# A change to a kernel

A Trainium2 kernel in raw Bass. Each change is traced through the code before it is run; then its result is given, and at the end why.

## The inputs

From the reference program:

~~~python
D_MODEL = 1024
BATCH = 1
SEQ = 256
DEPTH = 2
DEC_BATCH = 8
DEC_SEQ = 16
PAST_LEN = 128
CHUNK = 64
N_META = 16
MIX_WIDTH = D_MODEL
ATTN_WIDTH = MIX_WIDTH // 2
POOL_WIDTH = MIX_WIDTH - ATTN_WIDTH
HEAD_DIM = 64
N_HEADS = ATTN_WIDTH // (2 * HEAD_DIM)
POOL_WINDOWS = (2, 4, 8, 16)
N_POOL_GROUPS = len(POOL_WINDOWS)
POOL_GROUP_WIDTH = POOL_WIDTH // N_POOL_GROUPS
POOL_STATE = max(POOL_WINDOWS) - 1
IN_COLS = 3 * ATTN_WIDTH + POOL_WIDTH
N_EXPERTS = 16
N_EXPERT_GROUPS = 4
EXPERTS_PER_GROUP = N_EXPERTS // N_EXPERT_GROUPS
TOP_K = 2
D_EXPERT = D_MODEL // 2
Q_BLOCK = 128
ALPHA = (2 * DEPTH) ** 0.25
BETA = (8 * DEPTH) ** -0.25
LN_EPS = 1e-5
kernel_name = 'hybrid_stream_diffattn_pool_grouped_moe'
_drawn_inputs = setup_inputs
def setup_inputs(seed: int = 0) -> dict:
    key = jax.random.key(seed)
    ks = jax.random.split(key, 24)
    f32 = jnp.float32
    def nrm(k, shape, scale):
        return jax.random.normal(k, shape, f32) * scale
    v_col_scale = jnp.ones((IN_COLS,), f32).at[2 * ATTN_WIDTH:3 * ATTN_WIDTH].set(BETA)
    return {
        'x_prompt': nrm(ks[0], (BATCH, SEQ, D_MODEL), 1.0),
        'x_sample': nrm(ks[1], (DEC_BATCH, DEC_SEQ, D_MODEL), 1.0),
        'cache_k': nrm(ks[2], (DEPTH, DEC_BATCH, PAST_LEN, N_HEADS, 2 * HEAD_DIM), 1.0),
        'cache_v': nrm(ks[3], (DEPTH, DEC_BATCH, PAST_LEN, N_HEADS, 2 * HEAD_DIM), BETA),
        'state_pool': nrm(ks[4], (DEPTH, DEC_BATCH, POOL_STATE, POOL_WIDTH), 1.0),
        'meta_tokens': nrm(ks[5], (N_META, D_MODEL), 1.0),
        'ln_in_g': 1.0 + nrm(ks[6], (D_MODEL,), 0.05),
        'ln_in_b': nrm(ks[7], (D_MODEL,), 0.02),
        'w_in': nrm(ks[8], (DEPTH, D_MODEL, IN_COLS), D_MODEL ** -0.5) * v_col_scale,
        'lambda_qk': nrm(ks[9], (DEPTH, 4, HEAD_DIM), 0.1),
        'subln_w': 1.0 + nrm(ks[10], (DEPTH, 2 * HEAD_DIM), 0.05),
        'w_pool': nrm(ks[11], (DEPTH, N_POOL_GROUPS, POOL_GROUP_WIDTH, POOL_GROUP_WIDTH), POOL_GROUP_WIDTH ** -0.5),
        'pool_scale': 1.0 + nrm(ks[12], (DEPTH, POOL_WIDTH), 0.1),
        'w_out': nrm(ks[13], (DEPTH, MIX_WIDTH, D_MODEL), MIX_WIDTH ** -0.5 * BETA),
        'ln1_g': 1.0 + nrm(ks[14], (DEPTH, D_MODEL), 0.05),
        'ln1_b': nrm(ks[15], (DEPTH, D_MODEL), 0.02),
        'router_w': nrm(ks[16], (D_MODEL, N_EXPERTS), D_MODEL ** -0.5),
        'router_b': nrm(ks[17], (N_EXPERTS,), 0.01),
        'w_gate': nrm(ks[18], (DEPTH, N_EXPERTS, D_MODEL, D_EXPERT), D_MODEL ** -0.5),
        'w_up': nrm(ks[19], (DEPTH, N_EXPERTS, D_MODEL, D_EXPERT), D_MODEL ** -0.5),
        'w_down': nrm(ks[20], (DEPTH, N_EXPERTS, D_EXPERT, D_MODEL), D_EXPERT ** -0.5 * BETA),
        'ln2_g': 1.0 + nrm(ks[21], (DEPTH, D_MODEL), 0.05),
        'ln2_b': nrm(ks[22], (DEPTH, D_MODEL), 0.02),
    }
def setup_inputs(seed=0):
    import zlib
    import numpy as np
    out = dict(_drawn_inputs(seed))
    spreads = {}
    factors = {}
    for name, (base, spread) in spreads.items():
        noise = np.random.default_rng([zlib.crc32(name.encode()), seed]).standard_normal(out[name].shape)
        drawn = base * np.exp(spread * noise) if base else spread * noise
        out[name] = __import__('jax').numpy.asarray(drawn.astype(out[name].dtype))
    for name, factor in factors.items():
        out[name] = (out[name] * factor).astype(out[name].dtype)
    return out
~~~

## The kernel

This version passes the check below. Parts that the changes do not touch are left out, as marked.

~~~python
from contextlib import ExitStack
import numpy as np
import concourse.bass as bass
from concourse import mybir
F32 = mybir.dt.float32
F32R = mybir.dt.float32r
I32 = mybir.dt.int32
U32 = mybir.dt.uint32
ALU = mybir.AluOpType
ACT = mybir.ActivationFunctionType
X = mybir.AxisListType.X
DEPTH, D, NMETA, SEQ, DB, DS, PAST = 2, 1024, 16, 256, 8, 16, 128
P = 128
KT = D // P
# ... lines 15 to 17 left out
WIDE = NTOK + 2
TC = [16, 144, 272, 0]
TN = [128, 128, 128, 16]
# ... lines 21 to 127 left out
def program(nc, t, o):
    ctx = ExitStack()
    with ctx:
# ... lines 131 to 137 left out
        def sem(name):
            return ctx.enter_context(nc.semaphore(name))
        PS = ctx.enter_context(nc.psum_tensor("PS", [P, 8, 512], F32))
        ring = sb("ring", [P, SLOTS, CH])
        H = sb("H", [P, 4, D])
        FT = sb("FT", [P, KT, WIDE])
        QK = sb("QK", [P, 2 * HEADS * NTOK])
        CT = sb("CT", [P, C_END - 0])
        M = sb("M", [P, 7216])
# ... lines 147 to 204 left out
        xg = [M[:, 1024 * i:1024 * i + 1024] for i in range(2)]
# ... lines 206 to 212 left out
        FTlo = rounded("FTlo", "FT", 0, KT * WIDE)[:, :].rearrange("p (k n) -> p k n", k=KT)
        diag = [N[:, 1536 + 128 * i:1664 + 128 * i] for i in range(4)]
        wo_hi = [rounded(f"wo_hi{i}", "ring", s * CH, CH)[:, :].rearrange("p (k n) -> p k n", k=KT)
                 for i, s in enumerate((1, 4))]
        XOq = rounded("XOq", "QK", 0, 2 * NTOK)[:, :].rearrange("p (k n) -> p k n", k=2)
        XOhi = rounded("XOhi", "FT", 0, KT * WIDE)[:, :].rearrange("p (k n) -> p k n", k=KT)
        OTlo = rounded("OTlo", "M", 2048, HEADS * NTOK)[:, :].rearrange("p (k n) -> p k n", k=HEADS)
        D4lo = rounded("D4lo", "DD", 0, 4 * NTOK)[:, :].rearrange("p (k n) -> p k n", k=4)
        h_hi, h_lo = rounded("h_hi", "M", 6656, 512), rounded("h_lo", "DD", 1024, 512)
        h_hi_end, h_lo_end = rounded("h_hi_end", "M", 2048, 512), rounded("h_lo_end", "M", 2560, 512)
        ob = [M[:, 4096 + 1024 * i:5120 + 1024 * i] for i in range(2)]
        hid = M[:, 6144:6656]
        gb = M[:, 3648:5696].rearrange("p (k n) -> p k n", k=2)
        gb_two = M[:, 0:2048].rearrange("p (k n) -> p k n", k=2)
        END = DEPTH - 1
        seat_gate = N[:, 400:416]
        at_two = N[:, 416:432].rearrange("p (t k e) -> p t k e", t=4, k=2)
        at_end = N[:, 432:440].rearrange("p (t e) -> p t e", t=4)
        spread = rounded("spread", "N", 440, 2 * NTOK)[:, :].rearrange("p (e n) -> p e n", e=2)
        seat_end = [N[:, 1300 + 512 * e:1812 + 512 * e].rearrange("p (t s) -> p t s", t=4) for e in range(2)]
        ob_hi = [rounded(f"ob_hi{i}", "M", 4096 + 1024 * i, 1024) for i in range(2)]
        ob_lo = [x_hi[1], x_lo[1]]
        zeros = H[64:P, 3, :]
        SUM_BANKS = [5, 2, 0, 5]
        TURN_BANKS = [(4, 7), (2, 3), (5, 6), (1, 1)]
        square_rows = M[:, 2048:3072]
        lq = N[:, 2048:2560].rearrange("p (l n) -> p l n", l=DEPTH)
        Z1 = [N[:, 2816 + 1024 * i:3840 + 1024 * i] for i in range(2)]
        Z2 = [N[:, 1024 * i:1024 * i + 1024] for i in range(2)]
        gained1 = Z1
        gained_rows = [N[:, 2816 + 1024 * i:3840 + 1024 * i] for i in range(2)]
        xs = nc.dram_tensor("xs", (NTOK, D), F32, kind="Internal").ap()
        ys = [nc.dram_tensor(f"ys{l}", (2 * NTOK, D), F32, kind="Internal").ap() for l in range(DEPTH)]
        us = nc.dram_tensor("us", (DEPTH, DB, DS, AW), F32, kind="Internal").ap()
        landed = [sem(f"slot_landed{s}") for s in range(SLOTS)]
        x_in = [sem(f"x_in{j}") for j in range(4)]
        early_in, consts_in, lq_in, gb_in = sem("early_in"), sem("consts_in"), sem("lq_in"), sem("gb_in")
        ck_in, cv_in = sem("ck_in"), sem("cv_in")
        state_in, wpool_in = sem("state_in"), sem("wpool_in")
        lam_sum, lam_exp, lam_done, qz_zero = sem("lam_sum"), sem("lam_exp"), sem("lam_done"), sem("qz_zero")
        dve_step, pool_step, act_step = sem("dve_step"), sem("pool_step"), sem("act_step")
        ln_var, ln_rstd, z_done, h_done = sem("ln_var"), sem("ln_rstd"), sem("z_done"), sem("h_done")
        hx_ps, hx_dve, hx_act = sem("hx_ps"), sem("hx_dve"), sem("hx_act")
        k_turned, k_kept = sem("k_turned"), sem("k_kept")
        rw_gained, rw_in = sem("rw_gained"), sem("rw_in")
        ft_hi, wp_hi_done, wp_lo_done = sem("ft_hi"), sem("wp_hi_done"), sem("wp_lo_done")
        ft_lo = [sem(f"ft_lo{l}") for l in range(DEPTH)]
        proj_ps, proj_sb, qz_done = sem("proj_ps"), sem("proj_sb"), sem("qz_done")
        task_ps, task_act, task_dve = sem("task_ps"), sem("task_act"), sem("task_dve")
        score_ps, score_max, exp_done, w_done = sem("score_ps"), sem("score_max"), sem("exp_done"), sem("w_done")
        av_ps, sq_done, rs_done, o_scaled = sem("av_ps"), sem("sq_done"), sem("rs_done"), sem("o_scaled")
# ... lines 264 to 272 left out
            sem("hot_done"), sem("idx_in"), sem("idx_ps"), sem("idx_ready"), sem("routed"))
        xg_in = [sem(f"xg_in{i}") for i in range(2)]
        xg_zero = sem("xg_zero")
        xt_ps, xt_hi, xt_lo = sem("xt_ps"), sem("xt_hi"), sem("xt_lo")
        up_hi, up_lo, up_used = sem("up_hi"), sem("up_lo"), sem("up_used")
        down_hi, down_lo, down_used = sem("down_hi"), sem("down_lo"), sem("down_used")
        silu_done, hid_done = sem("silu_done"), sem("hid_done")
        ht_ps, ht_hi, ht_lo, o_sb = sem("ht_ps"), sem("ht_hi"), sem("ht_lo"), sem("o_sb")
        scat = [sem(f"scattered{i}") for i in range(2)]
        round_closed = sem("round_closed")
        h_scaled, mean_done = sem("h_scaled"), sem("mean_done")
        zeros_set, ys_zero = sem("zeros_set"), sem("ys_zero")
        share_ps, share_in = sem("share_ps"), sem("share_in")
        end_hi, h_turned, first_kept = sem("end_hi"), sem("h_turned"), sem("first_kept")
        half_end, end_lo = sem("half_end"), sem("end_lo")
        y_in = [sem(f"y_in{i}") for i in range(4)]
        comb = sem("combined")
        y_out = sem("y_out")
        rank_moved = sem("rank_moved")
        last_mean = sem("last_mean")
        seat0_done, shared = sem("seat0_done"), sem("shared")
        xt_half_ps, xt_half_hi, xt_half_lo = sem("xt_half_ps"), sem("xt_half_hi"), sem("xt_half_lo")
# ... lines 295 to 300 stand in the diff
        sum_kept, rest_in, ys_again = ([sem(f"{what}{l}") for l in range(DEPTH)]
                                       for what in ("sum_kept", "rest_in", "ys_again"))
        block = ctx.enter_context(nc.Block())
        OUT_SLOT = (0, 2)
        DENSE = [2, 1, 2, 1, 0, 0]
        def dense_use(s, l, rb):
            return DENSE[s] * l + PAIRS * rb
        def round_use(s, l, rb, r):
            return DENSE[s] * (l + 1) + PAIRS * (rb + r)
        def w_chunk(m):
            h, c = m // 4, m % 4
            lo = w_lo[:, h * CH:(h + 1) * CH]
            return (a.rearrange("p (k n) -> p k n", k=KT)[:, :, c * P:(c + 1) * P] for a in (ring[:, h, :], lo))
        def first_column(l, m):
            return NMETA if m % 4 == Q_ and l + 1 == DEPTH else 0
        def wp(n):
            return wp_hi[n % 4][:, :].rearrange("p (k e) -> p k e", k=KT)
        def quarter(s, j):
            c = s * CH + j * SUB
            return ring[:, s, j * SUB:(j + 1) * SUB], w_lo[:, c:c + SUB]
        def wo(half, quarter):
            k = slice(2 * quarter, 2 * quarter + 2)
# ... lines 323 to 348 left out
        def order(q):
            return (0, 1, 3, 2) if q == 0 else tuple(tiles_of((q - 1) // 2))
# ... lines 351 to 357 left out
        LN2 = [2, 4]
        TURNED = [0, 4, 8, 8]
        DVE_TURNS = 4
        def sum_count(l, n):
            return sum(len(order(LN2[m])) for m in range(l)) + n + 1
        def scattered_count(l, r, seated):
            return 16 * (PAIRS * r - l - (0 if seated else 1))
        def result_rows(l, k, j):
            return ys[l][NTOK * k + P * j:NTOK * k + P * j + TN[j], :]
# ... lines 367 to 377 left out
        def _(sp):
            def load(s, view):
                n = view.shape[-1]
                sp.dma_start(ring[:, s, :].rearrange("p (k n) -> p k n", n=n), view).then_inc(landed[s], 16)
# ... lines 382 to 385 left out
            def load_up(l, e, s, E, dense):
                for n, (w, was) in enumerate((("w_gate", dense[0]), ("w_up", dense[1]))):
                    if was is None:
                        sp.wait_ge(up_used, 8 * E - 12 + 4 * n)
                    else:
                        sp.wait_ge(*was)
                    load(s + n, expert_pairs(t[w], l, e))
            def load_down(l, e, s, E, was):
                if was is None:
                    sp.wait_ge(down_used, 4 * E - 4)
                else:
                    sp.wait_ge(*was)
                load(s, expert(t["w_down"], l, e))
            def round_(l, E0, first_round):
                d = [(proj_ps, 16 * l + 1 + max(POS[4 * h + c] for c in range(4))) for h in range(HEADS)]
                projected = (op_ps, 4 * l + len(tiles_of(l)))
                if first_round:
                    sp.wait_ge(*d[3])
# ... lines 404 to 406 left out
                    sp.wait_ge(*projected)
                    load(4, expert_pairs(t["w_up"], l, 1))
                    sp.wait_ge(xg_in[1], 16 * (PAIRS * rb + 1))
# ... lines 410 to 414 left out
                    load_down(l, 0, 5, E0, None)
                    load_up(l, 2, 0, E0 + 2, [None] * 2)
                    load_down(l, 1, 2, E0 + 1, None)
                load_up(l, 3, 3, E0 + 3, [None] * 2)
                load_down(l, 2, 5, E0 + 2, None)
                with sp.Fori(2, PAIRS) as i:
                    e = 2 * i
                    load_up(l, e, 0, E0 + e, [None] * 2)
                    load_down(l, e - 1, 2, E0 + e - 1, None)
                    load_up(l, e + 1, 3, E0 + e + 1, [None] * 2)
                    load_down(l, e, 5, E0 + e, None)
            def load_in(l, s, more, rb):
                if l > 0:
                    last = [(up_used, 128 * more + 116), (up_used, 128 * more + 120), (down_used, 64 * rb),
                            (up_used, 128 * more + 124)]
                    sp.wait_ge(*last[s])
                load(s, t["w_in"][l, :, s * 512:(s + 1) * 512].rearrange("(k p) n -> p k n", p=P))
            rb = 0
            sp.dma_start(H[:, 0, :], t["x_prompt"][0, 0:P, :]).then_inc(x_in[0], 16)
            sp.dma_start(H[:, 1, :], t["x_prompt"][0, P:2 * P, :]).then_inc(x_in[1], 16)
            sp.dma_start(H[0:NMETA, 3, :], t["meta_tokens"]).then_inc(x_in[3], 16)
            sp.dma_start(H[:, 2, :], t["x_sample"].rearrange("b t n -> (b t) n")).then_inc(x_in[2], 16)
            for l in range(DEPTH):
                if l > 0:
                    for j in range(4):
                        sp.wait_ge(y_in[j], 32 * l)
                for s in (1, 3, 2) if l > 0 else range(4):
                    load_in(l, s, more if l > 0 else 0, rb)
                    if l == 0 and s == 0:
                        for k, row in ((0, t["ln_in_g"]), (1, t["ln_in_b"])):
                            sp.dma_start(gb[:, k, :], row.partition_broadcast(P)).then_inc(gb_in, 16)
                        sp.dma_start(lq.rearrange("p l n -> p (l n)"),
                                     t["lambda_qk"].rearrange("l i d -> (l i d)").partition_broadcast(P)
                                     ).then_inc(lq_in, 16)
                        sp.dma_start(CT[:, C_EARLY:C_END], t["table"][:, C_EARLY:C_END]).then_inc(consts_in, 16)
                for half, s in enumerate(OUT_SLOT):
                    sp.wait_ge(proj_ps, 16 * l + 1 + max(POS[4 * s + c] for c in range(4)))
                    load(s, t["w_out"][l, :, 512 * half:512 * half + 512].rearrange("(k p) n -> p k n", p=P))
                    if l == 0:
                        if half == 0:
                            sp.wait_ge(zeros_set, 1)
                        sp.dma_start(ys[half][0:768, :].rearrange("(a p) n -> p a n", p=64),
# ... lines 457 to 462 stand in the diff
                with sp.If(more > 0):
                    with sp.Fori(1, R) as r:
                        load_down(l, NE - 1, 2, 16 * (rb + r) - 1, None)
                        round_(l, 16 * (rb + r), False)
                rb = rb + R
                if l + 1 < DEPTH:
                    load_in(l + 1, 0, more, rb)
                load_down(l, NE - 1, 2, 16 * rb - 1, None)
                sp.wait_ge(xt_ps, 16 * rb)
                for k, row in ((0, t["ln2_g"][l]), (1, t["ln2_b"][l])):
                    sp.dma_start(gb_two[:, k, :], row.partition_broadcast(P)).then_inc(gb_in, 16)
            for j in tiles_of(DEPTH - 1):
                dst = o["y_prompt"][0, P * j:P * (j + 1), :] if j < 2 else o["y_sample"].rearrange("b t n -> (b t) n")
                if j < 2:
                    sp.wait_ge(h_done, ln_count(LN2[-1], j))
                    sp.dma_start(dst, H[:, j, :]).then_inc(y_out, 16)
                    continue
                for half in range(2):
                    sp.wait_ge(h_done, ln_count(LN2[-1], j) + half)
                    sp.dma_start(dst[:, 512 * half:512 * (half + 1)], H[:, j, 512 * half:512 * (half + 1)]
                                 ).then_inc(y_out, 16)
            sp.wait_ge(y_out, 64)
        @block.tensor
        def _(pe):
# ... lines 487 to 503 left out
            def turn_sum(l, n):
# ... lines 505 to 509 left out
                for ks in (range(DVE_TURNS), range(DVE_TURNS, KT)):
                    for k in ks:
                        bank, at = turned_at(q, n, k)
                        mm = pe.transpose(PS[:, bank, at:at + TN[j]], H[0:TN[j], j, k * P:(k + 1) * P],
                                          ident[0:TN[j], 0:TN[j]])
                    mm.then_inc(hx_ps, 1)
            def turn_h(l, n):
                j = order(LN2[l])[n]
# ... lines 518 to 521 left out
                for k in range(KT):
                    at = turn_at(n, k)
                    mm = pe.matmul(PS[:, TURN_BANKS[n][k // 4], at:at + TN[j]], H[0:TN[j], j, k * P:(k + 1) * P],
                                   diag[n][0:TN[j], 0:TN[j]], start=True, stop=True)
                mm.then_inc(h_turned, 1)
            def logits(l, n):
# ... lines 528 to 532 left out
                for k in range(KT):
                    mm = pe.matmul(PS[0:TN[j], 4, 0:NE], FT[:, k, TC[j]:TC[j] + TN[j]], rwg[:, k, :], start=(k == 0),
# ... lines 535 to 704 left out
            def av(l, i):
# ... lines 706 to 719 left out
                else:
# ... lines 721 to 727 left out
                    pe.sem_inc(cv_used, 1)
# ... lines 729 to 830 left out
            def first_x(l, n):
# ... lines 832 to 835 left out
                for k in range(KT):
                    mm = pe.matmul(PS[:, 2 + k // 4, k % 4 * P:(k % 4 + 1) * P], H[0:TN[j], j, k * P:(k + 1) * P],
# ... lines 838 to 851 left out
            def route(l):
# ... lines 853 to 870 left out
                first_x(l, last).then_inc(xt_ps, 1)
# ... lines 872 to 874 left out
            def moe_round(l, rb, r, seated):
                def turn_x(i, par):
# ... lines 877 to 881 left out
                    for k in range(KT):
                        mm = pe.transpose(PS[:, 2 + k // 4, k % 4 * P:(k % 4 + 1) * P],
                                          xg[par][:, k * P:(k + 1) * P], ident)
                    mm.then_inc(xt_ps, 1)
# ... lines 886 to 949 left out
                def down_end(E, bank):
# ... lines 951 to 962 left out
                    pe.sem_inc(down_used, 2)
# ... lines 964 to 970 left out
                def end_sum(n, e):
                    j = order(LN2[l])[n]
# ... lines 973 to 981 left out
                def end_sums():
# ... lines 983 to 990 left out
                    for n in range(2, len(order(LN2[l]))):
# ... lines 992 to 1076 left out
        def _(dve):
# ... lines 1078 to 1086 left out
            def ln_front(q, j):
                n = TN[j]
                st = stats[0:n, j, :]
                for half in range(2):
                    c = did(dve.bn_stats(st[:, 6 * half:6 * half + 6], H[0:n, j, half * 512:(half + 1) * 512]))
                after(c)
                then(dve.bn_aggr(st[:, 12:14], st[:, 0:12]))
                dve.tensor_scalar(st[:, 14:15], st[:, 13:14], EPS, None, ALU.add).then_inc(ln_var, 1)
            def ln_z(n):
# ... lines 1096 to 1101 left out
                dve.tensor_scalar(Z2[n % 2][0:rows], H[0:rows, j, :], st[:, 12:13], st[:, 15:16], ALU.subtract,
                                  ALU.mult).then_inc(z_done, 1)
            def ln_h_gain(q, n, out):
# ... lines 1105 to 1107 left out
                return did(dve.scalar_tensor_tensor(out, H[0:TN[j], j, :], stats[0:TN[j], j, 12:13],
                                                    gb[0:TN[j], 0, :], ALU.subtract, ALU.mult))
            def ln_h_shift(q, n, src, gained_at):
                j = order(q)[n]
                after(gained_at)
                dve.scalar_tensor_tensor(H[0:TN[j], j, :], src, stats[0:TN[j], j, 15:16], gb[0:TN[j], 1, :], ALU.mult,
                                         ALU.add).then_inc(h_done, 1)
            def turned_h(n):
# ... lines 1116 to 1119 left out
                for k in range(DVE_TURNS):
                    c = C_LN + k
                    bank, at = turned_at(0, n, k)
                    last = dve.tensor_scalar(FT[:, k, TC[j]:TC[j] + TN[j]], PS[:, bank, at:at + TN[j]],
                                             CT[:, c:c + 1], CT[:, c + KT:c + KT + 1], ALU.mult, ALU.add)
                last.then_inc(hx_dve, 1)
            def turned_sum(q, n):
# ... lines 1127 to 1129 left out
                dve.tensor_copy(FT[:, 0:DVE_TURNS, TC[j]:TC[j] + TN[j]],
                                PS[:, bank, :].rearrange("p (k n) -> p k n", k=DVE_TURNS)[:, :, 0:TN[j]]
                                ).then_inc(hx_dve, 1)
            def router_gained(l):
# ... lines 1134 to 1138 left out
                for k, x in enumerate((rwg, rwb)):
                    last = did(dve.tensor_reduce(rw_sum[:, k, :], x[:, :, :].rearrange("p k e -> p e k"), X, ALU.add))
                after(last)
                dve.sem_inc(rw_gained, 1)
# ... lines 1143 to 1150 left out
            def ft_rest(q, n):
# ... lines 1152 to 1154 left out
                dve.tensor_tensor(FTlo[:, :, c], FT[:, :, c], FThi[:, :, c].bitcast(F32), ALU.subtract
# ... lines 1156 to 1164 left out
            def front(l, i):
# ... lines 1166 to 1171 left out
                if kind == "meta":
                    xm = x[0:NMETA].rearrange("p m n -> p (m n)")[:, 0:128].rearrange("p (g n) -> p g n", g=8)
                    mx = small[0:NMETA, 48:56]
                    then(dve.tensor_tensor(xm.rearrange("p (m h) n -> p m (h n)", m=2), PS[0:NMETA, 2:4, 0:64],
                                           CT[0:NMETA, C_DM:C_DM + 128].rearrange("p (m n) -> p m n", m=2), ALU.add))
# ... lines 1177 to 1181 left out
                then(dve.scalar_tensor_tensor(x[:, :, 0:n], CT[:, col:col + n].unsqueeze(1).broadcast_to([P, 2, n]),
                                              SLOPES[h] / SCALE, PS[:, 2:4, 0:n], ALU.mult, ALU.add))
                then(dve.tensor_reduce(sm[:, 0:2], x[:, :, 0:n], X, ALU.max))
                dve.tensor_scalar(sm[:, 2:4], sm[:, 0:2], -SCALE, None, ALU.mult).then_inc(score_max, 1)
            def back(l, i):
# ... lines 1187 to 1192 left out
                if kind == "meta":
                    xm = x[0:NMETA].rearrange("p m n -> p (m n)")[:, 0:128].rearrange("p (g n) -> p g n", g=8)
                    s = small[0:NMETA, 56:64]
                    then(dve.tensor_reduce(s, xm, X, ALU.add))
# ... lines 1197 to 1201 left out
                    w_read[i] = did(dve.tensor_tensor(
                        Wt[0:NMETA, 0:64].rearrange("p (h n) -> p h n", h=HEADS), xm[:, 0:4, :], xm[:, 4:8, :],
                        ALU.add))
                else:
# ... lines 1206 to 1210 left out
                    w_read[i] = did(dve.scalar_tensor_tensor(Wt[:, 0:n], x[:, 1, 0:n], sm[:, 8:9], Wt[:, 0:n],
                                                             ALU.mult, ALU.add))
                after(w_read[i])
                dve.sem_inc(w_done, 1)
# ... lines 1215 to 1232 left out
            def o_scale(l, i):
                dve.wait_ge(rs_done, BASE[l] + i + 1)
                if UNITS[l][i][0] == "meta":
# ... lines 1236 to 1240 left out
                    dve.sem_inc(task_dve, 1)
                    dve.sem_inc(o_scaled, 1)
# ... lines 1243 to 1253 left out
            def choose(l, n, offset_at, placed_at, between=None):
# ... lines 1255 to 1268 left out
                then(dve.scalar_tensor_tensor(sel[p], e, rcp[p, 0:1], rb_[p], ALU.mult, ALU.add))
                s4 = sel[p].rearrange("p (g e) -> p g e", g=NG)
                c = did(dve.tensor_tensor(pairs6[p, :, 0:3], s4[:, :, 0:3], s4[:, :, 1:4], ALU.add))
                c = did(dve.tensor_tensor(pairs6[p, :, 3:5], s4[:, :, 0:2], s4[:, :, 2:4], ALU.add))
                c = did(dve.tensor_tensor(pairs6[p, :, 5:6], s4[:, :, 0:1], s4[:, :, 3:4], ALU.add))
# ... lines 1274 to 1280 left out
                then(dve.tensor_tensor(t0[p].rearrange("p (g e) -> p g e", g=NG), s4,
                                       pen[p].unsqueeze(2).broadcast_to([TN[j], NG, EPG]), ALU.add))
# ... lines 1283 to 1286 left out
                dve.tensor_tensor(mask[p, j, :], oh[p, j, 0, :], oh[p, j, 1, :], ALU.add).then_inc(mask_done, 1)
# ... lines 1288 to 1299 left out
            def seat(l, n):
# ... lines 1301 to 1309 left out
                dve.sem_inc(rank_read, 1)
                placed_at = did(dve.tensor_reduce(place[p, j, :], wide2[p], X, ALU.add))
                if n + 1 == len(order(LN1[l])):
                    made_hot(l, n, placed_at)
                    then(dve.tensor_tensor(counts[p], rank, mask[p, j, :], ALU.add))
                return placed_at
            def index(rb, r, bank):
                dve.wait_ge(idx_ps, rb + r + 1)
                dve.tensor_scalar(idx[:, :, :], PS[:, bank, 0:2 * NE].rearrange("p (k e) -> p k e", k=2), FAR, None,
                                  ALU.add).then_inc(idx_ready, 1)
                return dve.tensor_copy(seat_gate, PS[:, bank, 2 * NE:3 * NE])
            def last_share(l, partial):
                dve.wait_ge(share_ps, l + 1)
                after(partial)
                dve.tensor_tensor(seat_gate, seat_gate, PS[:, 5, 0:NE], ALU.add).then_inc(share_in, 1)
            def count_rounds(l):
# ... lines 1326 to 1329 left out
                then(dve.tensor_reduce(many[0:1, 3:4], many[0:1, 0:3], X, ALU.add))
                dve.tensor_copy(more_rounds[:, :], many[0:1, 3:4]).then_inc(routed, 1)
            def reseat(l, rb, r):
                dve.wait_ge(round_closed, rb + r)
# ... lines 1334 to 1345 left out
            def moe_round(l, rb, r, seated):
# ... lines 1347 to 1395 left out
                def last_rest(half):
# ... lines 1397 to 1400 left out
                    if half == 1:
                        dve.wait_ge(end_lo, 2 * l + 2)
                        dve.sem_inc(o_sb, 1)
                def end_places():
# ... lines 1405 to 1410 left out
                    for p, T in groups:
                        c = did(dve.tensor_tensor(at_end[p, T], at_two[p, T, 0, :], at_two[p, T, 1, :], ALU.add))
# ... lines 1413 to 1467 left out
                else:
                    split_up(0, 0, 0, range(3))
                    turned(0, 0)
                pair(0, True, False)
                with dve.Fori(1, PAIRS - 1) as i:
                    pair(i, False, False)
                pair(PAIRS - 1, False, True)
                if seated:
                    dve.wait_ge(routed, l + 1)
                    more = dve.value_load(more_rounds[0:1, 0:1], min_val=0, max_val=3)
                hid_turned(PAIRS - 1, 1, (h_hi_end, h_lo_end))
                if seated:
                    split_down(PAIRS - 1, 1, range(4))
                    first_rest()
                    last_rest(0)
                    last_rest(1)
                    return more
                else:
                    split_down(PAIRS - 1, 1, range(2))
                    result(PAIRS - 1, 0)
                    split_down(PAIRS - 1, 1, range(2, 4))
            def sum_added(l, n, accum_out):
                j = order(LN2[l])[n]
                bank = SUM_BANKS[n]
                dve.wait_ge(sum_ps, sum_count(l, n))
                dve.wait_ge(y_in[j], 32 * (l + 1))
                h = H[0:TN[j], j, :].rearrange("p (b n) -> p b n", b=2)
                return dve.scalar_tensor_tensor(h, PS[0:TN[j], bank:bank + 2, :], 1.0, h, ALU.mult,
                                                ALU.add, accum_out=accum_out)
            def mean_taken(l, n):
                j = order(LN2[l])[n]
                st = stats[0:TN[j], j, :]
                c = did(sum_added(l, n, st[:, 12:13]))
                after(c)
                dve.sem_inc(first_kept if n == 0 else comb, 1)
                dve.tensor_scalar(st[:, 13:14], st[:, 12:13], -1.0 / D, None, ALU.mult).then_inc(mean_done, 1)
            def gained_here(l, n):
                j = order(LN2[l])[n]
                p = slice(0, TN[j])
                if n == 0:
                    dve.wait_ge(gb_in, 32 * (LN2[l] + 1))
                dve.wait_ge(mean_done, sum_count(l, n))
                dve.wait_ge(ln_var, ln_count(LN2[l], n))
                dve.scalar_tensor_tensor(H[p, j, :], H[p, j, :], stats[p, j, 13:14], gb_two[p, 0, :], ALU.add,
                                         ALU.mult).then_inc(h_gained, 1)
            def bias_rest(l):
                b = C_LN + 16 * LN2[l] + KT
                dve.wait_ge(bias_hi, 1)
                dve.tensor_tensor(FTlo[:, :, NTOK:WIDE], CT[:, b:b + KT].unsqueeze(2).broadcast_to([P, KT, 2]),
                                  FThi[:, :, NTOK:WIDE].bitcast(F32), ALU.subtract).then_inc(ft_lo[l + 1], 1)
            def rows_finished(l):
                dve.wait_ge(h_turned, 4)
                dve.wait_ge(ln_rstd, ln_count(LN2[l], 3))
                for n, j in enumerate(tiles_of(l + 1)):
                    dve.scalar_tensor_tensor(H[:, j, :], H[:, j, :], stats[:, j, 15:16], gb_two[:, 1, :], ALU.mult,
                                             ALU.add).then_inc(h_done, 2 if n == 2 else 1)
            def gained(l, n):
                j = order(LN2[l])[n]
                p = slice(0, TN[j])
                if n == 0:
                    dve.wait_ge(gb_in, 32 * (LN2[l] + 1))
                dve.wait_ge(mean_done, sum_count(l, n))
                return did(dve.scalar_tensor_tensor(gained_rows[n % 2][p], H[p, j, :], stats[p, j, 13:14],
                                                    gb_two[p, 0, :], ALU.add, ALU.mult))
            def shifted(l, n, c, parts=(slice(0, D),)):
                j = order(LN2[l])[n]
                p = slice(0, TN[j])
                after(c)
                dve.wait_ge(ln_rstd, ln_count(LN2[l], n))
                for d in parts:
                    dve.scalar_tensor_tensor(H[p, j, d], gained_rows[n % 2][p, d], stats[p, j, 15:16],
                                             gb_two[p, 1, d], ALU.mult, ALU.add).then_inc(h_done, 1)
            def turned_rest(l, n):
                j = order(LN2[l])[n]
# ... lines 1542 to 1548 left out
            def other_rounds(l, rb, R):
                for n in range(len(tiles_of(l))):
                    sum_added(l, n, None).then_inc(sum_kept[l], 1)
                    if n == 0:
                        dve.wait_ge(sum_kept[l], 1)
                        dve.sem_inc(first_kept, 1)
# ... lines 1555 to 1561 left out
            def closing(l):
                if l + 1 == DEPTH:
# ... lines 1564 to 1570 left out
                    shifted(l, 2, gain_at, (slice(0, 512), slice(512, D)))
# ... lines 1572 to 1610 left out
            for l in range(DEPTH):
                then(dve.tensor_tensor(l4[:, l, 0:4:2, :], l4[:, l, 0:4:2, :], l4[:, l, 1:4:2, :], ALU.mult))
                last = dve.tensor_reduce(lam[:, 2 + 2 * l:4 + 2 * l], l4[:, l, 0:4:2, :], X, ALU.add)
                last.then_inc(lam_sum, 1)
            for n in range(4):
                h = H[0:TN[order(0)[n]], order(0)[n], :]
# ... lines 1617 to 1621 left out
            for l in range(DEPTH):
                then(dve.tensor_tensor(lam[:, l:l + 1], lam[:, 3 + 2 * l:4 + 2 * l], lam[:, 2 + 2 * l:3 + 2 * l],
                                       ALU.subtract))
                then(dve.tensor_scalar(lam[:, l:l + 1], lam[:, l:l + 1], -LAM_INIT[l], None, ALU.add))
# ... lines 1626 to 1628 left out
            for l in range(DEPTH):
# ... lines 1630 to 1653 left out
                for n, j in enumerate(tiles):
# ... lines 1655 to 1659 left out
                    c = did(dve.scalar_tensor_tensor(H[0:rows, j, :], H[0:rows, j, :], ALPHA,
                                                     PS[0:rows, b:b + 2, :].rearrange("p k n -> p (k n)"), ALU.mult,
                                                     ALU.add, accum_out=st[:, 13:14] if last else None))
                    after(c)
                    dve.sem_inc(res_done, 1)
                    if last:
                        dve.tensor_scalar(st[:, 12:13], st[:, 13:14], 1.0 / D, None, ALU.mult).then_inc(last_mean, 1)
# ... lines 1667 to 1704 left out
        def _(act):
# ... lines 1706 to 1714 left out
            def load_cv(l, h):
                if h > 0:
                    act.wait_ge(cv_used, HEADS * l + h)
                elif l > 0:
                    act.wait_ge(h_done, ln_count(LN2[l - 1], 3))
                act.dma_start(M[:, 1024:2048], t["cache_v"][l, h]).then_inc(cv_in, 16)
            def turned_sum(q, n):
# ... lines 1722 to 1724 left out
                act.activation(FT[:, DVE_TURNS:KT, TC[j]:TC[j] + TN[j]],
                               PS[:, bank, :].rearrange("p (k n) -> p k n", k=KT - DVE_TURNS)[:, :, 0:TN[j]], ACT.Copy
                               ).then_inc(hx_act, 1)
            def turned_h(n):
                j = order(0)[n]
                act.wait_ge(hx_ps, 2 * n + 2)
                for k in range(DVE_TURNS, KT):
                    c = C_LN + k
                    bank, at = turned_at(0, n, k)
                    last = act.activation(FT[:, k, TC[j]:TC[j] + TN[j]], PS[:, bank, at:at + TN[j]],
                                          ACT.Identity, bias=CT[:, c + KT:c + KT + 1], scale=CT[:, c:c + 1])
                last.then_inc(hx_act, 1)
            def ft_split(q, n):
# ... lines 1738 to 1741 left out
                act.activation(FThi[:, :, c], FT[:, :, c], ACT.Copy).then_inc(ft_hi, 1)
# ... lines 1743 to 1750 left out
            def squared_rows(l, n):
                j = order(LN2[l])[n]
                p = slice(0, TN[j])
                act.wait_ge(mean_done, sum_count(l, n))
                if n >= 1:
                    act.wait_ge(ln_var, ln_count(LN2[l], n - 1))
                act.activation(square_rows[p], H[p, j, :], ACT.Square, bias=stats[p, j, 13:14], accum_out=stats[p, j, 14:15]).then_inc(ln_var, 1)
            def squared_last(l, j):
                p = slice(0, TN[j])
                act.wait_ge(last_mean, l + 1)
                act.activation(square_rows[p], H[p, j, :], ACT.Square, scale=-1.0, bias=stats[p, j, 12:13],
                               accum_out=stats[p, j, 14:15]).then_inc(ln_var, 1)
            def diagonal(l, n):
                j = order(LN2[l])[n]
                p = slice(0, TN[j])
                act.wait_ge(ln_rstd, ln_count(LN2[l], n))
                act.activation(diag[n][p, 0:TN[j]], ident[p, 0:TN[j]], ACT.Copy, scale=stats[p, j, 15:16]
                               ).then_inc(diag_done, 1)
            def bias_rounded(l):
                b = C_LN + 16 * LN2[l] + KT
                act.activation(FThi[:, :, NTOK:WIDE], CT[:, b:b + KT].unsqueeze(2).broadcast_to([P, KT, 2]), ACT.Copy
                               ).then_inc(bias_hi, 1)
            def turned_hi(l, n):
                j = order(LN2[l])[n]
# ... lines 1775 to 1831 left out
            def u_rows(l, g):
# ... lines 1833 to 1835 left out
                else:
                    act.wait_ge(h_done, ln_count(LN2[l - 1], 3) if l else ln_count(0, 3))
# ... lines 1838 to 1902 left out
            def moe_round(l, rb, r, seated):
                E0 = 16 * (rb + r)
                def turned(i, par):
                    E = E0 + 2 * i + par
                    act.wait_ge(xt_ps, E + 1)
                    act.activation(x_hi[par][:, :].rearrange("p (b n) -> p b n", b=2), PS[:, 2:4, :], ACT.Copy
                                   ).then_inc(xt_hi, 1)
                def turned_half(half):
                    if half == 0:
                        act.wait_ge(xt_half_ps, l + 1)
                    else:
                        act.wait_ge(xt_ps, E0 + 1)
# ... lines 1915 to 2171 left out
        def _(pool):
            steps = [0]
            def then(ins):
                steps[0] += 1
                ins.then_inc(pool_step, 1)
                pool.wait_ge(pool_step, steps[0])
            half = CT[:, C_HALF:C_HALF + 1]
            def ln_power(q, n):
                p = slice(0, TN[order(q)[n]])
                j = order(q)[n]
                pool.wait_ge(ln_var, ln_count(q, n))
                if q in LN1 and n + 1 == len(order(q)):
                    then(pool.tensor_scalar(stats[p, j, 14:15], stats[p, j, 14:15], 1.0 / D, EPS, ALU.mult, ALU.add))
                pool.tensor_tensor(stats[p, j, 15:16], stats[p, j, 14:15], half[p, 0:1], ALU.pow
                                   ).then_inc(ln_rstd, 1)
            def h_prepared(l):
                for j in tiles_of(l):
                    h = H[0:TN[j], j, :]
                    last = pool.tensor_scalar(h, h, ALPHA, 0.0, ALU.mult, ALU.add)
                last.then_inc(h_scaled, 1)
            def row_power(l, n):
                j = order(LN2[l])[n]
                st = stats[0:TN[j], j, :]
                pool.wait_ge(ln_var, ln_count(LN2[l], n))
                then(pool.tensor_scalar(st[:, 14:15], st[:, 14:15], 1.0 / D, EPS, ALU.mult, ALU.add))
# ... lines 2197 to 2207 stand in the diff
                        pool.dma_start(H[0:TN[j], j, :], result_rows(l, k, j), accum_op=ALU.add).then_inc(rest_in[l], 16)
                    pool.wait_ge(rest_in[l], 16 * (k + 1) * len(tiles_of(l)))
            def pooling_sums(l, g):
                pool.wait_ge(proj_sb, 16 * l + POS[chunk_of(U_, g)] + 1)
                dec = ue[:, EXT:EW].rearrange("p (b n) -> p b n", b=DB)
                if 4 * l + g > 0:
                    pool.wait_ge(d4_done, 4 * l + g)
                pool.memset(ue[:, 0:STATE], 0.0)
                pool.tensor_copy(ue[:, STATE:EXT], D4[:, g, 0:NMETA + SEQ])
                if g == 0:
                    pool.wait_ge(task_act, emptied(l, TASK[l]["state", 0])[1])
                pool.tensor_copy(dec[:, :, 0:STATE], stT[:, GROUP[g], :].rearrange("p (b n) -> p b n", b=DB))
                then(pool.tensor_copy(dec[:, :, STATE:STATE + DS],
                                      D4[:, g, DEC:NTOK].rearrange("p (b n) -> p b n", b=DB)))
                src, s, lo = ue, 1, 0
                for n in range(GROUP[g] + 1):
                    dst = (wa, wb)[n % 2]
                    lo += s
                    then(pool.tensor_tensor(dst[:, lo:EW], src[:, lo:EW], src[:, lo - s:EW - s], ALU.add))
                    src, s = dst, 2 * s
            def pooling_means(l, g):
                dec = ue[:, EXT:EW].rearrange("p (b n) -> p b n", b=DB)
                w = GROUP[g]
# ... lines 2231 to 2233 left out
                then(pool.tensor_scalar(win[:, STATE:EW], win[:, STATE:EW], 1.0 / WINDOWS[w], 0.0, ALU.mult, ALU.add))
# ... lines 2235 to 2243 left out
            def rms_power(l, i):
# ... lines 2245 to 2247 left out
                then(pool.tensor_scalar(rs[p, c], ssq[p, c], EPS, 0.0, ALU.add, ALU.add))
# ... lines 2249 to 2251 left out
            def gather(e):
                pool.indirect_dma_start(xg[e % 2], None, xs, bass.IndirectOffsetOnAxis(ap=idx[:, 0, e:e + 1], axis=0),
                                        bounds_check=last_row, oob_is_err=False).then_inc(xg_in[e % 2], 16)
            def share(l, n):
# ... lines 2256 to 2260 left out
                for m in (8, 4, 2):
                    then(pool.tensor_tensor(wide_p[p, :, 0:m], wide_p[p, :, 0:m], wide_p[p, :, m:2 * m],
                                            ALU.add))
                then(pool.tensor_tensor(pick_p[p], wide_p[p, :, 0], wide_p[p, :, 1], ALU.add))
                then(pool.tensor_tensor(psum_p[p], pick_p[p, 0:1], pick_p[p, 1:2], ALU.add))
# ... lines 2266 to 2270 left out
            def rows_out(l, n):
                j = order(LN1[l])[n]
                pool.wait_ge(h_done, ln_count(LN1[l], n))
                pool.dma_start(xs[P * j:P * j + TN[j], :], H[0:TN[j], j, :]).then_inc(xs_out, 16)
            def moe_round(l, rb, r, first):
                E0 = 16 * (rb + r)
                pool.wait_ge(idx_ready, rb + r + 1)
                pool.sem_inc(pool_past_wait, 1)
# ... lines 2279 to 2281 left out
                for e in (2, 3):
                    if e == 3 or not first:
                        pool.wait_ge(xt_ps, E0 + e - 1)
                        pool.sem_inc(pool_past_wait, 1)
                    gather(e)
                    if e == 2 and first:
                        share(l, len(order(LN1[l])) - 1)
                if first:
                    h_prepared(l)
                    pool.wait_ge(ys_zero, 64)
                for e in range(NE):
                    if e + 4 < NE:
                        pool.wait_ge(xt_ps, E0 + e + 3)
                        pool.sem_inc(pool_past_wait, 1)
                        gather(e + 4)
                    if first and e + 2 >= NE:
                        continue
                    pool.wait_ge(o_sb, E0 + e + 1)
                    pool.sem_inc(pool_past_wait, 1)
                    pool.indirect_dma_start(ys[l], bass.IndirectOffsetOnAxis(ap=idx[:, 1, e:e + 1], axis=0), ob[e % 2],
                                            None, bounds_check=last_result, oob_is_err=False
                                            ).then_inc(scat[e % 2], 16)
                for par in range(2):
                    pool.wait_ge(scat[par], scattered_count(l, rb + r + 1, False))
                pool.sem_inc(round_closed, 1)
                if first:
                    results_added(l)
            pool.memset(zeros, 0.0).then_inc(zeros_set, 1)
            pool.wait_ge(zeros_set, 1)
            pool.wait_ge(early_in, 16)
            for j in range(4):
                ln_power(0, j)
            pool.wait_ge(consts_in, 16)
            rb = 0
            for l in range(DEPTH):
                pooling_sums(l, 0)
                pooling_means(l, 0)
                rms_power(l, 0)
                for g in range(1, 3):
                    pooling_sums(l, g)
                    rms_power(l, 3 * g - 2)
                    pooling_means(l, g)
                    rms_power(l, 3 * g - 1)
                    rms_power(l, 3 * g)
                pooling_sums(l, 3)
                xo_rest(l, "heads01")
                rms_power(l, 7)
                pooling_means(l, 3)
                xo_rest(l, "pool0")
                xo_rest(l, "pool1")
                rms_power(l, 8)
                xo_rest(l, "pool2")
# ... lines 2334 to 2345 left out
                    ln_power(LN1[l], n)
                    if n == 0:
                        if l == 0:
                            xo_rest(l, "meta")
                        pool.wait_ge(cv_used, HEADS * (l + 1))
                        pool.memset(M[:, 0:2048], 0.0).then_inc(xg_zero, 1)
                    if n >= 1:
                        if n + 1 < len(tiles):
                            share(l, n - 1)
                        rows_out(l, n - 1)
                rows_out(l, len(tiles) - 1)
                share(l, len(tiles) - 2)
                pool.wait_ge(xg_zero, l + 1)
                pool.wait_ge(xs_out, 64 * l + 16 * len(tiles_of(l)))
                moe_round(l, rb, 0, True)
                pool.wait_ge(routed, l + 1)
                more = pool.value_load(more_rounds[0:1, 0:1], min_val=0, max_val=3)
                R = more + 1
                done = steps[0]
                with pool.If(more < 1):
                    for n in range(len(tiles_of(l))):
                        row_power(l, n)
                steps[0] = done
                with pool.Else():
                    for j in tiles_of(l):
                        pool.wait_ge(y_in[j], 32 * (l + 1))
                    pool.dma_start(ys[l][0:768, :].rearrange("(a p) n -> p a n", p=64),
                                   zeros.unsqueeze(1).broadcast_to([64, 12, D])).then_inc(ys_again[l], 16)
                    pool.dma_start(ys[l][768:2 * NTOK, :], zeros[0:32]).then_inc(ys_again[l], 16)
                    pool.wait_ge(ys_again[l], 32)
                    with pool.Fori(1, R) as r:
                        moe_round(l, rb, r, False)
                    rest_added(l)
                    for n in range(len(tiles_of(l))):
                        row_power(l, n)
                rb = rb + R
_INS = ["x_prompt", "x_sample", "cache_k", "cache_v", "state_pool", "meta_tokens", "ln_in_g", "ln_in_b", "w_in",
        "lambda_qk", "w_pool", "w_out", "ln1_g", "ln1_b", "w_gate", "w_up", "w_down", "ln2_g", "ln2_b"]
_OUTS = [("y_prompt", (1, SEQ, D)), ("y_sample", (DB, DS, D)),
         ("new_k_prompt", (DEPTH, 1, NMETA + SEQ, HEADS, 2 * HD)), ("new_v_prompt", (DEPTH, 1, NMETA + SEQ, HEADS, 2 * HD)),
         ("new_pool_prompt", (DEPTH, 1, STATE, AW)),
         ("new_k_sample", (DEPTH, DB, DS, HEADS, 2 * HD)), ("new_v_sample", (DEPTH, DB, DS, HEADS, 2 * HD)),
         ("new_pool_sample", (DEPTH, DB, STATE, AW))]
def layout(inputs):
    w, ck, cv = (np.asarray(inputs[n]) for n in ("w_in", "cache_k", "cache_v"))
    w4 = w.reshape(DEPTH, D, 4, HEADS, P).transpose(0, 1, 3, 2, 4).copy()
    w4[:, :, :, U_] = w4[:, :, list(GROUP), U_].copy()
    wo = np.asarray(inputs["w_out"]).copy()
    wo[:, AW:] = wo[:, AW:].reshape(DEPTH, NG, P, D)[:, list(GROUP)].reshape(DEPTH, AW, D)
    paired = {}
    for name in ("w_gate", "w_up"):
# ... lines 2397 to 2423 left out
~~~

## The check

Each version is built for the chip and then run in the instruction-level simulator with its race detector on. The run must end, and the outputs must be finite and agree with the reference within bounds. A version can fail by a data race, a semaphore race, a deadlock, NaN or inf, wrong values, a read of memory that it has not written, or a refusal by the build. The simulator fills memory that was never written with NaN and refuses most reads of bytes that still belong to an earlier tile.

## Change 1, to the kernel above

~~~diff
--- before.py
+++ after.py
@@ -295,6 +295,7 @@
         pool_past_wait = sem("pool_past_wait")
         seat_end_done, spread_ps, spread_sb, sum_ps = (
             sem("seat_end_done"), sem("spread_ps"), sem("spread_sb"), sem("sum_ps"))
+        second_in = sem("second_in")
         h_gained, diag_done, bias_hi, shift_in = (
             sem("h_gained"), sem("diag_done"), sem("bias_hi"), sem("shift_in"))
         shift_cols = sb("shift_cols", [P, 16])
@@ -457,6 +458,9 @@
                                      zeros.unsqueeze(1).broadcast_to([64, 12, D])).then_inc(ys_zero, 16)
                         sp.dma_start(ys[half][768:2 * NTOK, :], zeros[0:32]).then_inc(ys_zero, 16)
                 round_(l, 16 * rb, True)
+                sp.wait_ge(xt_ps, 16 * rb + 16)
+                sp.wait_ge(round_closed, rb + 1)
+                sp.dma_start(xg[0], result_rows(l, 1, 2)).then_inc(second_in, 16)
                 sp.wait_ge(routed, l + 1)
                 more = sp.value_load(more_rounds[0:1, 0:1], min_val=0, max_val=3)
                 R = more + 1
@@ -2197,11 +2201,15 @@
                 pool.tensor_tensor(st[:, 15:16], st[:, 14:15], half[0:TN[j], 0:1], ALU.pow).then_inc(ln_rstd, 1)
             def results_added(l):
                 pool.wait_ge(h_scaled, l + 1)
-                for k in range(2):
-                    for j in order(LN2[l]):
-                        if k == 1:
-                            pool.wait_ge(y_in[j], 32 * l + 16)
-                        pool.dma_start(H[0:TN[j], j, :], result_rows(l, k, j), accum_op=ALU.add).then_inc(y_in[j], 16)
+                for j in order(LN2[l]):
+                    if j != 2:
+                        pool.dma_start(H[0:TN[j], j, :], result_rows(l, 0, j), accum_op=ALU.add).then_inc(y_in[j], 16)
+                pool.wait_ge(second_in, 16 * (l + 1))
+                pool.tensor_tensor(H[:, 2, :], H[:, 2, :], xg[0], ALU.add).then_inc(y_in[2], 16)
+                for j in order(LN2[l]):
+                    pool.wait_ge(y_in[j], 32 * l + 16)
+                    pool.dma_start(H[0:TN[j], j, :], result_rows(l, 0 if j == 2 else 1, j), accum_op=ALU.add
+                                   ).then_inc(y_in[j], 16)
             def rest_added(l):
                 for k in range(2):
                     for j in tiles_of(l):
~~~

### Trace

1. The diff, hunk by hunk.
 - Hunk 1 adds one semaphore, `second_in`.
 - Hunk 2, on the sync queue after `round_(l, 16 * rb, True)`, adds waits on `xt_ps` at 16·rb+16 and on `round_closed` at rb+1. It then adds a DMA from `result_rows(l, 1, 2)` in DRAM into `xg[0]`, raising `second_in` by 16.
 - Hunk 3 rewrites `results_added` on Pool. Tiles other than 2 get half k=0 by accumulating DMA. Tile 2 gets half k=1 by a Pool `tensor_tensor` from `xg[0]`, raising `y_in[2]` by 16. A second loop then adds half 1 to the other tiles and half 0 to tile 2.

2. Hunk 1: the name `second_in` is not otherwise printed. It receives 16 per layer, and its only wait is `pool.wait_ge(second_in, 16 * (l + 1))`: 16 for l=0, 32 for l=1. Only one such DMA is in flight per value, because layer 1's DMA comes after layer 0's results were consumed. The name and counts are consistent.

3. Hunk 2, source rows. `TC[2]` is 272 and `TN[2]` 128, so NTOK is 400 and `ys[l]` has 800 rows. `result_rows(l, 1, 2)` is rows 400+256=656 up to 784, in bounds, shape [128, 1024], equal to `xg[0]` = `M[:, 0:1024]`.
 Are those rows final? Pool raises `round_closed` after waiting both `scat` semaphores at `scattered_count(l, rb + r + 1, False)`. For l=0, rb=0 that is 16·(8−0−1)=112, seven scatters per parity, which are experts 0 to 13. The last two are skipped by `if first and e + 2 >= NE: continue`. The zero fill was waited for by `pool.wait_ge(ys_zero, 64)`. So the DRAM read is ordered after its writers.

4. Hunk 2, do the new waits hang? The DMA queue now stalls before `load_down(l, NE - 1, 2, ...)`, the down weights of expert 15. `round_closed` at rb+1 needs `o_sb` at E0+14, for experts 0 to 13.
 The last Fori trip, i=7, has e=14 and issues up 14, down 13, up 15 and down 14. So everything expert 13 needs is already queued. `xt_ps` at 16·rb+16 needs expert 15's input transposed. Its gather is issued at trip e=11 on `xt_ps` E0+14, and a transpose of x precedes that expert's up and down products. The tensor engine's exact order is left out, but neither printed wait depends on expert 15's down weights. No cycle shows.

5. Hunk 2, earlier users of `xg[0]`. The gather of expert 14 writes `xg[0]`, and `turn_x` reads it, ending in `mm.then_inc(xt_ps, 1)`. Waiting for `xt_ps` at 16·rb+16 puts the new write after the last such read. `xg[0]` is therefore free on its past side.

6. Hunk 2, later users of those bytes. `gb_two = M[:, 0:2048].rearrange("p (k n) -> p k n", k=2)`, so `gb_two[:, 0, :]` is exactly `M[:, 0:1024]`, the same bytes as `xg[0]`. The sync queue writes it near the end of the same layer with `sp.dma_start(gb_two[:, k, :], row.partition_broadcast(P)).then_inc(gb_in, 16)`.
 The only wait directly before it is `sp.wait_ge(xt_ps, 16 * rb)`. In the l=0 case with one round, rb has become 1, so the wait is 16, already met by the new wait. What stands between the new DMA and this one, with `more` = 0?
 - `sp.wait_ge(routed, l + 1)`: raised by the vector engine in `count_rounds`, which comes from routing, not from the new transfer.
 - `with sp.If(more > 0)`: not taken.
 - `load_in(1, 0, more, 1)` waits `up_used` 116: tensor engine progress on the up products.
 - `load_down(0, 15, 2, 15, None)` waits `down_used` 4·15−4=56: tensor engine progress over earlier downs.
 None waits on `second_in`, on `y_in[2]`, or on anything Pool raises after its `tensor_tensor`.

7. Could the queue itself order the two DMAs? Both are issued from sync. The Trainium skill's DMA page (DMA: Bandwidth & Descriptors) says two DMAs on one engine or queue are not ordered in completion, and only the completion semaphore orders them. So the write of result rows into `M[:, 0:1024]` and the write of the `ln2_g` broadcast into the same bytes are two unordered writes.

8. The read side. Pool runs `pool.wait_ge(second_in, 16 * (l + 1))`, then reads `xg[0]` in the `tensor_tensor`. That orders it after the new DMA, but not before the `gb_two` write, which never waits for Pool here. In a one-round layer Pool may be reading result rows while the gain row lands. Even if queue order were granted for the two writes, this read against that write stays open.
 In the old code `results_added` did not touch `M`, so `xt_ps` alone sufficed for `gb_two`. Layer 1 has the same shape: its `gb_two` DMA waits for `xt_ps` 16·rb only.

9. The rest of hunk 3. `H[:, 2, :]` was scaled by `h_prepared`, closed by `pool.wait_ge(h_scaled, l + 1)`. The `tensor_tensor` operands are SBUF on Pool, [128, 1024] fp32, legal. The tile-2 accumulating DMA is behind `pool.wait_ge(y_in[j], 32 * l + 16)`, which for j=2 only the `tensor_tensor` can meet. The other tiles also have one increment outstanding each. Totals remain 32 per tile and layer, matching `dve.wait_ge(y_in[j], 32 * (l + 1))`. Both halves are added once to every tile.
 An engine increment of 16 is unusual, though other printed engine instructions raise by 2 (`h_done`). The printed code does not settle a builder rule on this.

10. With `more` above 0, round 1's gather into `xg[0]` comes from Pool after `results_added`, behind the wait on `y_in[2]`, so that reuse is ordered. The final `gb_two` write then waits for later rounds' `xt_ps`, which depend on those gathers. Only the one-round path is open, and reaching it depends on the routing of the drawn inputs. `max_val=3` permits more rounds, but with 16 experts of 128 seats and about 400 tokens at top 2 (800 places, near 50 per expert), one round is likely.

11. Weighing. The arithmetic, counts and bounds hold, and no deadlock is seen. The fault is the overlap of `xg[0]` with `gb_two[:, 0, :]`: a DMA write unordered with the new DMA write and with Pool's read. It is present in any one-round layer whatever the timing. Wrong values in tile 2 or in the gain row could follow, but the race detector should meet the overlap first. The forecast is a data race on `M[:, 0:1024]`.

Verdict before the run: it fails with a data race (chance of passing: 4 in 100).

### Result

The version failed with a data race.

~~~text
RaceCondition: Single-core race (core 0)
WRITE(M) without proper synchronization with prior op WRITE(M) that updates second_in to 16, but this WRITE only waited on second_in >= 0. Both are SDMA packets (numbered per (queue, engine) ring, over the whole run, in the order their producers registered them): prior is packets on HWDGE queue of SP (qSPDynamicHW) engines 0,1,2,3,4,5,6,7,8,9,10,11,12,13,14,15 (#65 on engine 0); current is packets on HWDGE queue of SP (qSPDynamicHW) engines 0,1,2,3,4,5,6,7,8,9,10,11,12,13,14,15 (#68 on engine 0): same ring (engine 0), but no packet from #65 up to (not including) #68 carries DMB or WB, and a bi [cut]
Prior Instruction I-183 :  SP DMACopy wait:S[round_closed]>=1 out=[dt.float32@M_set:[[7216, 128], [1, 1024]]] in=[dt.float32@ys0_set+671744:[[1024, 128], [1, 1024]]] queue=qSPDynamicHW mode=Copy oob_is_err=True cce_op=AluOpType.bypass single_packet=False ant_dge_precooked=True  update:S[second_in]+=16
Current Instruction I-363 :  SP DMACopy wait:S[xt_ps]>=R[SP_tmp_352] out=[dt.float32@M_set:[[7216, 128], [1, 1024]]] in=[dt.float32@in_ln2_g_set:[[0, 128], [1, 1024]]] queue=qSPDynamicHW mode=Copy oob_is_err=True cce_op=AluOpType.bypass single_packet=False ant_dge_precooked=True  update:S[gb_in]+=16
~~~

## Trying a fix

Steps 6 to 8 of the trace found this: prior I-183 (`second_in`) and current I-363 (`gb_in`, #68), both on SP, write `M[:, 0:1024]`. SP must wait for Pool's `tensor_tensor`, which covers the write and the read; waiting on `second_in` alone would leave the read open.

~~~diff
--- before.py
+++ after.py
@@ -474,4 +474,5 @@
                 load_down(l, NE - 1, 2, 16 * rb - 1, None)
                 sp.wait_ge(xt_ps, 16 * rb)
+                sp.wait_ge(y_in[2], 32 * l + 16)
                 for k, row in ((0, t["ln2_g"][l]), (1, t["ln2_b"][l])):
                     sp.dma_start(gb_two[:, k, :], row.partition_broadcast(P)).then_inc(gb_in, 16)
~~~

Only the `tensor_tensor` can bring `y_in[2]` to 16 in layer 0 and 48 in layer 1, and it waits for `second_in`. The later DMA increment is issued after Pool's own wait on that count, so it is harmless. No printed line before the Pool add needs `gb_in`, and expert 15's down weights are already queued, so a deadlock is unlikely. A second race hidden in left-out lines is the remaining risk, a small one. Chance of passing: 88 in 100.

The patched version stopped with an error in the simulator.

~~~text
RuntimeError: Attempt to update semaphore #213 y_in2 in software dma but it must start at 0 and instead its value is 16
~~~

### A second try, on top of the first

The first try neither cured nor disproved the race: the run now stops at a fault that the change also carries and that had not been reported. A software DMA may update `y_in2` only if that semaphore starts at 0, and its value is 16. Change 1's Pool `tensor_tensor` raises `y_in[2]` by 16 before tile 2's first accumulating DMA from Pool in layer 0. The semaphore must be raised by DMAs alone, yet still gain 32 per layer for the printed waits at `32 * (l + 1)` and `32 * l`. So the Pool add goes through `then`, which counts in `pool_step` and waits, and half 0 of tile 2 arrives as two DMAs over disjoint columns, 16 each. SP's added wait becomes `32 * l + 32`; both DMAs follow the add, so it covers the read of `xg[0]`.

~~~diff
--- before.py
+++ after.py
@@ -474,5 +474,5 @@
                 load_down(l, NE - 1, 2, 16 * rb - 1, None)
                 sp.wait_ge(xt_ps, 16 * rb)
-                sp.wait_ge(y_in[2], 32 * l + 16)
+                sp.wait_ge(y_in[2], 32 * l + 32)
                 for k, row in ((0, t["ln2_g"][l]), (1, t["ln2_b"][l])):
                     sp.dma_start(gb_two[:, k, :], row.partition_broadcast(P)).then_inc(gb_in, 16)
@@ -2207,9 +2207,13 @@
                         pool.dma_start(H[0:TN[j], j, :], result_rows(l, 0, j), accum_op=ALU.add).then_inc(y_in[j], 16)
                 pool.wait_ge(second_in, 16 * (l + 1))
-                pool.tensor_tensor(H[:, 2, :], H[:, 2, :], xg[0], ALU.add).then_inc(y_in[2], 16)
+                then(pool.tensor_tensor(H[:, 2, :], H[:, 2, :], xg[0], ALU.add))
                 for j in order(LN2[l]):
+                    if j == 2:
+                        for c in (slice(0, 512), slice(512, D)):
+                            pool.dma_start(H[:, 2, c], result_rows(l, 0, 2)[:, c], accum_op=ALU.add
+                                           ).then_inc(y_in[2], 16)
+                        continue
                     pool.wait_ge(y_in[j], 32 * l + 16)
-                    pool.dma_start(H[0:TN[j], j, :], result_rows(l, 0 if j == 2 else 1, j), accum_op=ALU.add
-                                   ).then_inc(y_in[j], 16)
+                    pool.dma_start(H[0:TN[j], j, :], result_rows(l, 1, j), accum_op=ALU.add).then_inc(y_in[j], 16)
             def rest_added(l):
                 for k in range(2):
~~~

Now only Pool's DMAs raise `y_in[2]`: from 0 to 32 in layer 0, then to 64. The two column halves touch no common byte, and every printed wait asks for both. `then` orders the add before them. SP's gain row waits for their end, and no printed step of that sum needs `gb_in`, so no cycle shows. A left-out wait on a half count, or another hidden fault in a left-out line, could still fail it. Chance of passing: 86 in 100.

The patched version passed the check.

The run confirms that the race and the semaphore refusal are gone in the simulator; the patched version was not run on a chip. The patch cures both, but SP's wait on `y_in[2]` orders more than needed: both row loads now wait for tile 2's column DMAs too, although only the gain row meets `xg[0]`. A semaphore raised by the Pool add would do. "must be raised by DMAs alone" says more than the message does: the message says "it must start at 0".

## Why change 1 failed

The deciding rule is the DMA skill page's, and step 7 applies it: one queue or ring does not order two writes, and the ordering that a kernel author has is a wait that rests on the first one's completion semaphore. Before the change `xt_ps` sufficed for `gb_two`, because on the one-round path nothing touched `xg[0]` after the transposes.

The first try's run showed a second fault of the change. A semaphore that a software DMA raises must be 0 at the first such use, as the Trainium skill's page DMA: Bandwidth & Descriptors also asks. The old `results_added` kept this, since its accumulating DMAs from Pool alone raised `y_in[2]`. The change let a compute instruction raise it first.

A chip can be harmed by the first fault: result rows may land over the gain row, or the gain row may land before Pool reads. Not run there.

The trace in hindsight. The forecast was right for the fault reported first, and for the right cause. Step 6 decided it by matching `xg[0]` to `gb_two[:, 0, :]`, and step 7 by refusing queue order as completion order. Step 3's first row, 656, agrees with the message: 656·1024=671744. Step 4 rested partly on left-out tensor code, and the passing run, which keeps both new waits, bears out that they do not hang.

Step 9 checked the totals of `y_in[2]` and doubted the increment of 16 by a Pool instruction, but not the value that the first software DMA would find there. The first try's run answers the doubt: the increment was carried out, and the DMA after it was refused. The read-against-write pair of step 8 is not named by any message; the patched version orders it as well, so no run tested it alone.

To carry over. When a dead buffer is borrowed for a new DMA, list every later writer of the same bytes under other view names, and check that each is ordered after the borrowed data's landing and last read, and not merely after the event that guarded the old use. When a compute instruction takes over a DMA's increment, check also that a software DMA's semaphore still starts at 0.
